# A change to a kernel

A Trainium2 kernel in raw Bass. Each change is traced through the code before it is run; then its result is given, and at the end why.

## The inputs

From the reference program:

~~~python
D_MODEL = 1024
BATCH = 1
SEQ = 256
DEPTH = 2
GRID_W = 64
RMS_EPS = 1e-6
NA_HEADS = 8
NA_HEAD_DIM = 64
NA_WIDTH = NA_HEADS * NA_HEAD_DIM
NA_KR = 8
NA_KC = 16
NA_QC = 16
NA_KCB = 2 * NA_QC
NA_NCB = GRID_W // NA_QC
FN_GROUPS = 8
FN_GROUP_DIM = 64
FN_WIDTH = FN_GROUPS * FN_GROUP_DIM
EVEN_IN = 3 * NA_WIDTH + FN_WIDTH
EVEN_MIX = NA_WIDTH + FN_WIDTH
ML_HEADS = 8
ML_QK_DIM = 64
ML_V_DIM = 128
ML_QK_WIDTH = ML_HEADS * ML_QK_DIM
ML_WIDTH = ML_HEADS * ML_V_DIM
ML_CHUNK = 64
ODD_IN = 2 * ML_QK_WIDTH + 2 * ML_WIDTH + 4 * ML_HEADS
MOE_GROUPS = 4
MOE_EXPERTS_PER_GROUP = 8
MOE_EXPERTS = MOE_GROUPS * MOE_EXPERTS_PER_GROUP
MOE_TOP_K = 2
MOE_FF = 512
MOE_BLOCK = 256
N_EVEN = (DEPTH + 1) // 2
N_ODD = DEPTH // 2
kernel_name = 'hybrid_natten_fnet_mlstm_hmoe_encoder'
_drawn_inputs = setup_inputs
def setup_inputs(seed: int = 0) -> dict:
    key = jax.random.key(seed)
    ks = jax.random.split(key, 21)
    nrm = lambda k, shape, scale: scale * jax.random.normal(k, shape, jnp.float32)
    gate_base = jnp.asarray([0.0, 3.0, 0.0, 3.0], jnp.float32)[None, :, None]
    od_gate_bias = (gate_base + nrm(ks[9], (N_ODD, 4, ML_HEADS), 0.1)).reshape(N_ODD, 4 * ML_HEADS)
    return {
        'x': nrm(ks[0], (BATCH, SEQ, D_MODEL), 1.0),
        'ev_norm': 1.0 + nrm(ks[1], (N_EVEN, D_MODEL), 0.05),
        'ev_w_in': nrm(ks[2], (N_EVEN, D_MODEL, EVEN_IN), D_MODEL ** -0.5),
        'ev_q_gain': 1.0 + nrm(ks[3], (N_EVEN, NA_HEAD_DIM), 0.05),
        'ev_k_gain': 1.0 + nrm(ks[4], (N_EVEN, NA_HEAD_DIM), 0.05),
        'ev_rel_bias': nrm(ks[5], (N_EVEN, NA_HEADS, 2 * NA_KR - 1, 2 * NA_KC - 1), 0.1),
        'ev_w_out': nrm(ks[6], (N_EVEN, EVEN_MIX, D_MODEL), EVEN_MIX ** -0.5),
        'od_norm': 1.0 + nrm(ks[7], (N_ODD, D_MODEL), 0.05),
        'od_w_in': nrm(ks[8], (N_ODD, D_MODEL, ODD_IN), D_MODEL ** -0.5),
        'od_gate_bias': od_gate_bias,
        'od_h_gain': 1.0 + nrm(ks[10], (N_ODD, ML_WIDTH), 0.05),
        'od_w_out': nrm(ks[11], (N_ODD, ML_WIDTH, D_MODEL), ML_WIDTH ** -0.5),
        'moe_norm': 1.0 + nrm(ks[12], (DEPTH, D_MODEL), 0.05),
        'moe_w_rg': nrm(ks[13], (DEPTH, D_MODEL, MOE_GROUPS), D_MODEL ** -0.5),
        'moe_b_rg': nrm(ks[14], (DEPTH, MOE_GROUPS), 0.01),
        'moe_w_re': nrm(ks[15], (DEPTH, D_MODEL, MOE_EXPERTS), D_MODEL ** -0.5),
        'moe_b_re': nrm(ks[16], (DEPTH, MOE_EXPERTS), 0.01),
        'moe_w_gate': nrm(ks[17], (DEPTH, MOE_EXPERTS, D_MODEL, MOE_FF), D_MODEL ** -0.5),
        'moe_w_up': nrm(ks[18], (DEPTH, MOE_EXPERTS, D_MODEL, MOE_FF), D_MODEL ** -0.5),
        'moe_w_down': nrm(ks[19], (DEPTH, MOE_EXPERTS, MOE_FF, D_MODEL), MOE_FF ** -0.5),
    }
def setup_inputs(seed=0):
    import zlib
    import numpy as np
    out = dict(_drawn_inputs(seed))
    spreads = {}
    factors = {}
    for name, (base, spread) in spreads.items():
        noise = np.random.default_rng([zlib.crc32(name.encode()), seed]).standard_normal(out[name].shape)
        drawn = base * np.exp(spread * noise) if base else spread * noise
        out[name] = jnp.asarray(drawn.astype(out[name].dtype))
    for name, factor in factors.items():
        out[name] = (out[name] * factor).astype(out[name].dtype)
    return out
~~~

## The kernel

This version passes the check below. Parts that the changes do not touch are left out, as marked.

~~~python
from contextlib import ExitStack
import numpy as np
import concourse.bass as bass
from concourse import mybir
P = 128
F32 = mybir.dt.float32
I32 = mybir.dt.int32
ALU = mybir.AluOpType
ACT = mybir.ActivationFunctionType
AX = mybir.AxisListType.X
ENG = mybir.EngineType
D = 1024
T = 256
TT = T // P
DC = D // P
# ... lines 16 to 32 left out
CAP = P // QUAD
# ... lines 34 to 45 left out
C_IDENT = 0
C_TRI = C_IDENT + P
# ... lines 48 to 54 left out
C0_CH = C0_SEQ + TT * 2 * HALF
C0_MASK = C0_CH + 3 * P
C0_SIZE = C0_MASK + GRID_W
C1_MASK = 0
C1_SEL = C1_MASK + 3 * T
C1_SIZE = C1_SEL + HEADS * P
QK_SCALE = (1.0, 64 ** -0.5)
def shape_constants():
    common = np.zeros((P, C_COMMON), np.float32)
    p = np.arange(P)
    common[:, C_IDENT:C_TRI] = np.eye(P)
    common[:, C_TRI:C_ONES] = p[:, None] < p[None, :]
    common[:, C_ONES:C_SLOTID] = 1.0
    common[:, C_SLOTID:C_RANKW] = np.arange(T + CAP)
    common[:, C_RANKW:C_THR] = (EXPERTS - np.arange(EXPERTS)) / (2 * EXPERTS)
    common[:, C_THR:C_COMMON] = CAP * np.arange(1, MAX_ROUNDS + 1) + 0.5
    l0 = np.zeros((P, C0_SIZE), np.float32)
    t = np.arange(T)
    ang = 2 * np.pi * ((t[:, None] * t[None, 0:HALF]) % T) / T
    norm = 1.0 / np.sqrt(T * 64)
    seq = np.concatenate([np.cos(ang), np.sin(ang)], axis=1) * norm
    l0[:, C0_SEQ:C0_CH] = seq.reshape(TT, P, 2 * HALF).transpose(1, 0, 2).reshape(P, -1)
    c = np.arange(64)
    ang = 2 * np.pi * ((c[:, None] * c[None, :]) % 64) / 64
    for j, m in enumerate((np.cos(ang), -np.sin(ang), np.sin(ang))):
        for g in range(2):
            o = C0_CH + j * P + 64 * g
            l0[64 * g:64 * g + 64, o:o + 64] = m
    qc = GRID_W - 1 - p % GRID_W
    lo = np.clip(qc - NA_WIN // 2, 0, GRID_W - NA_WIN)
    kc = np.arange(GRID_W)
    ok = (kc[None, :] >= lo[:, None]) & (kc[None, :] < lo[:, None] + NA_WIN)
    l0[:, C0_MASK:C0_SIZE] = np.where(ok, 0.0, NEG)
    l1 = np.zeros((P, C1_SIZE), np.float32)
    s, tt = p[:, None], t[None, :]
    fw0 = np.where(tt >= s, 0.0, NEG)
    bw1 = np.where(tt <= s + P, 0.0, NEG)
    bw0 = np.where(tt[:, :P] <= s, 0.0, NEG)
    fw1 = np.where(tt[:, :P] >= s, 0.0, NEG)
    l1[:, C1_MASK:C1_SEL] = np.concatenate([fw0, bw1, bw0, fw1], axis=1)
    for h in range(HEADS):
        l1[h % 4 * 32 + h, C1_SEL + h * P:C1_SEL + (h + 1) * P] = 1.0
    return common, l0, l1
# ... lines 98 to 105 stand in the diff
    with ctx:
        def sb(name, width, dt=F32):
            return ctx.enter_context(nc.sbuf_tensor(name, [P, width], dt))
        def sem(name):
            return ctx.enter_context(nc.semaphore(name))
        mem = sb("mem", SLOTS * SLOT + AREA)
        x = sb("x", TT * D)
        g_rows = sb("g_rows", P)
        g_cols = sb("g_cols", G_ROWS)
        g_dealt = sb("g_dealt", 3 * DC)
        cst = sb("cst", C_COMMON)
        w_route = sb("w_route", 2 * DC * ROUTE + CR - ROUTE)
        b_route = sb("b_route", 2 * ROUTE)
        w_gates = sb("w_gates", DC * 32)
        b_gates = sb("b_gates", 32)
        small = sb("small", 96)
        extra_i = sb("items_i", 8, I32)
        psum = ctx.enter_context(nc.psum_tensor("psum", [P, 8, 512], F32))
        def slot(n):
            return mem[:, PLACE[n] * SLOT:(PLACE[n] + 1) * SLOT]
        def carve(at, sizes):
            views, o = {}, 0
            for name, n in sizes:
                views[name] = at[:, o:o + n]
                o += n
            assert o <= at.shape[1], o
            return views
        area = mem[:, SLOTS * SLOT:SLOTS * SLOT + AREA]
        x3 = x[:, :].rearrange("p (t d) -> p t d", t=TT)
        x_in = slot(6)[:, 0:TT * D].rearrange("p (t d) -> p t d", t=TT)
        def g_norm(n):
            return (g_cols[:, G_EV:G_EV + DC], g_dealt[:, 0:DC], g_dealt[:, 2 * DC:3 * DC], g_dealt[:, DC:2 * DC])[n]
        g_moe = (g_norm(1), g_norm(3))
        def xnT_of(n):
            at = area if n % 2 else slot(4) if n == 0 else slot(3)
            return at[:, 0:DC * T].rearrange("p (c t) -> p c t", c=DC)
        ident = cst[:, C_IDENT:C_TRI]
        tri = cst[:, C_TRI:C_ONES]
        ones = cst[:, C_ONES:C_SLOTID]
        slotid = cst[:, C_SLOTID:C_RANKW]
        rankw = cst[:, C_RANKW:C_THR]
        thr = cst[:, C_THR:C_COMMON]
        fold_r = small[:, 40:40 + ROUTE]
        def bank(b):
            return psum[:, b, :]
        def up_bank(e):
# ... lines 152 to 159 stand in the diff
        BANK_C = (4, 2, 4, 6, 4, 6)
        DENSE = {"A": (0, 1, 2, 3, 9, 10), "C": (8, 9, 10, 0, 1, 2, 7, 8)}
        RING = {"B": tuple(range(SLOTS)), "D": (4, 1, 0, 2, 3, 9, 6, 10, 5, 7, 8)}
        landed = [sem(f"landed_{n}") for n in range(SLOTS)]
        used = {ph: sem(f"used_{ph}") for ph in "ABD"}
        total, arrived = [0] * SLOTS, {}
        for ph, n_loads in (("A", n_a), ("B", PIECES), ("C", n_c), ("D", PIECES)):
            for j in range(n_loads):
                if ph in RING and j // 3 == LOOP_AT:
                    continue
                n = DENSE[ph][j] if ph in DENSE else RING[ph][j % SLOTS]
                total[n] += 32 if ph in RING and j == SLOTS else 16
                arrived[ph, j] = (landed[n], total[n])
        def dense_slot(ph, j):
            return slot(DENSE[ph][j])
        def piece_slot(ph, n):
            return slot(RING[ph][n % SLOTS])
        def place(e):
            return e if e < LOOP_AT else e + 1
        def dense_source(ph, j):
            w_in, w_out, order = ((a["ev_w_in"], a["ev_w_out"], range(4)) if ph == "A"
                                  else (a["od_w_in"], a["od_w_out"], ORDER_C))
            w, b = (w_in, order[j]) if j < len(order) else (w_out, j - len(order))
            rows = "(p c) n -> p c n" if ph == "C" and j < len(order) else "(c p) n -> p c n"
            return w[0, :, b * 512:(b + 1) * 512].rearrange(rows, p=P)
        s_load = {n: sem(f"loaded_{n}") for n in
                  ("x", "x_low", "ident", "cst", "lc0", "lc1", "bias", "qkgain", "gains", "gmoe", "route", "gates")}
        s_first = [sem(f"landed_A_first_part_{k}") for k in range(3)]
        s_hd = sem("two_rows_of_last_down_landed")
        s_h3 = sem("third_row_of_last_down_landed")
        s_gh = {ph: sem(f"half_of_first_gate_used_{ph}") for ph in "BD"}
        s_warm = sem("warm_tile_ready")
        s_gr = sem("gains_in_psum")
        s_gc = sem("gains_copied")
        s_x = sem("x_ready")
        s_xd = sem("x_dealt")
        s_ssq = sem("squares_summed")
        s_ms = sem("mean_square_ready")
        s_rt = sem("root_ready")
        s_rs = sem("inv_rms_ready")
        s_xTp = sem("xnT_in_psum")
        s_xTv = sem("xnT_copied")
        s_xTa = sem("xnT_copied_act")
# ... lines 203 to 332 left out
        xc_lo = [xnT_of(2)[:, 0:DC // 2, t * P:(t + 1) * P] for t in range(TT)]
        xc_hi = [xnT_of(2)[:, DC // 2:DC, t * P:(t + 1) * P] for t in range(TT)]
# ... lines 335 to 359 left out
        def acc(g):
            return bank(g).rearrange("p (t n) -> p t n", t=TT), x3[:, :, g * COLS:(g + 1) * COLS]
        def x_by_rows(g):
            q = COLS // DC
            return x3.rearrange("p t (c q) -> p t q c", c=DC)[:, :, g * q:(g + 1) * q, :]
# ... lines 365 to 370 left out
        def _(sp):
            sp.dma_start(ident, a["c_common"][:, C_IDENT:C_TRI]).then_inc(s_load["ident"], 16)
# ... lines 373 to 419 left out
            for n in range(PIECES):
# ... lines 421 to 433 left out
                elif n == 6:
                    sp.wait_ge(s_ssq, 2)
                    sp.wait_ge(s_xTp, 4)
# ... lines 437 to 491 left out
        def _(pool):
# ... lines 493 to 496 left out
            for t in range(TT):
                pool.tensor_copy(x3[:, t].rearrange("p (c q) -> p c q", c=DC),
# ... lines 499 to 550 left out
        def _(act):
# ... lines 552 to 557 left out
            def norm(n):
                for t in range(TT):
# ... lines 560 to 563 left out
                    nc.scalar.activation(SQ[n][:, t * D:(t + 1) * D], (x3 if n else x_in)[:, t], ACT.Square,
# ... lines 565 to 568 left out
            def norm_by_tiles(n):
                act.wait_ge(s_load["gmoe"], 32)
                for t in range(TT):
                    act.wait_ge(s_x, TT * n - 1 + t)
                    nc.scalar.activation(SQ[n][:, t * SQ_STEP:t * SQ_STEP + D], x3[:, t], ACT.Square,
                                         accum_out=small[:, 8 + t:9 + t]).then_inc(s_ssq, 1)
                    act.wait_ge(s_xTp, TURNS_BEFORE[n] + 4 * t + 4)
                    nc.scalar.copy(xnT_of(n)[:, 6:8, t * P:(t + 1) * P],
# ... lines 577 to 631 left out
            for k, name in enumerate(("ev_q_gain", "ev_k_gain")):
                for half in range(2):
                    act.dma_start(small[64 * half:64 * half + 64, k:k + 1],
# ... lines 635 to 729 left out
            def h_squares(h):
                act.wait_ge(s_hb, 2 * (h + 1))
                for t in range(TT):
                    o = (h % 4 * TT + t) * P
                    nc.scalar.activation(C["squares"][:, o:o + P], h_c[:, t, h * ML_DV:(h + 1) * ML_DV],
                                         ACT.Square, accum_out=C["st"][:, 64 + 8 * t + h:65 + 8 * t + h]).then_inc(s_hsq, 1)
            def h_roots(h):
                act.wait_ge(s_hms, h + 1)
                nc.scalar.activation(h_stats(80, h), h_stats(80, h), ACT.Sqrt).then_inc(s_hrt, 1)
            def copy_hT(h):
                act.wait_ge(s_hTp, h + 1)
                nc.scalar.activation(mixT_c[:, h, :], bank(2 + h % 2)[:, 0:T], ACT.Copy,
                                     scale=g_cols[:, G_HEADS + h:G_HEADS + h + 1]).then_inc(s_hTa, 1)
            for h in range(HEADS):
                if h == 1:
                    sigmoid(1, 12)
                if h == 3:
                    copy_hT(0)
                forward(h)
                if h:
                    h_roots(h - 1)
                h_squares(h)
                if h == 3:
                    copy_hT(1)
                elif h > 3:
                    copy_hT(h - 2)
            h_roots(HEADS - 1)
            copy_hT(HEADS - 2)
            copy_hT(HEADS - 1)
            moe("D", 1)
            for g in (1, 3):
                act.wait_ge(ms[1]["final_a"], 2 * TT + g // 2 + 1)
                act.dma_start(out[0].rearrange("(t p) d -> p t d", p=P)[:, :, g * COLS:(g + 1) * COLS],
                              acc(g)[1]).then_inc(s_out, 16)
            act.wait_ge(s_out, 64)
        @block.vector
        def _(dve):
            V = nc.vector
            chain = [0]
            def join(n):
                chain[0] += n
                dve.wait_ge(dvc, chain[0])
            def link(ins):
# ... lines 773 to 783 stand in the diff
                if n == 0:
                    for c in range(DC):
                        dve.wait_ge(s_xTp, c // 4 + 1)
                        V.tensor_scalar(xnT_of(0)[:, c, 0:P], bank(c // 4)[:, c % 4 * P:(c % 4 + 1) * P], g_norm(0)[:, c:c + 1],
                                        None, ALU.mult).then_inc(s_xTv, 1)
                    for k in range(2):
                        dve.wait_ge(s_xTp, TT + k + 1)
                        V.tensor_tensor(xnT_of(0)[:, 4 * k:4 * k + 4, P:T], bank(2 + k).rearrange("p (c t) -> p c t", c=4),
# ... lines 792 to 804 stand in the diff
            def inv_rms(t):
                return small[:, 14 + t:15 + t]
            def root(t):
                return small[:, 12 + t:13 + t]
            def inv_square(t):
                return small[:, 16 + t:17 + t]
            def add_out(ph, nb, t):
                q = 512 // DC
                dve.wait_ge(s_proj[ph], 2 * t + nb + 1)
                dst = x3[:, t].rearrange("p (c q) -> p c q", c=DC)[:, :, nb * q:(nb + 1) * q]
                V.tensor_tensor(dst, dst, bank(4 + 2 * nb + t).rearrange("p (q c) -> p c q", c=DC),
                                ALU.add).then_inc(dvc, 1)
                join(1)
                if nb:
                    dve.sem_inc(s_x, 1)
            def moe(ph, l):
                s = ms[l]
                st = M["st"]
                n = 2 * l + 1
                lg = L3[:, :, 0:GROUPS]
                gm = st[:, 8:10]
                gmb = gm.unsqueeze(2).broadcast_to([P, TT, GROUPS])
                ge = st[:, 0:8].rearrange("p (t g) -> p t g", t=TT)
                w = [M["work"][:, j * 64:(j + 1) * 64] for j in range(8)]
                w4 = [v.rearrange("p (t g e) -> p t g e", t=TT, g=GROUPS) for v in w]
                w3 = [v.rearrange("p (t e) -> p t e", t=TT) for v in w]
                g1 = w[7][:, 0:8].rearrange("p (t g) -> p t g", t=TT)
                g2 = w[1][:, 0:8].rearrange("p (t g) -> p t g", t=TT)
                oh = [M["oh"][:, j * 64:(j + 1) * 64].rearrange("p (t e) -> p t e", t=TT) for j in range(2)]
                m3 = M["mask"].rearrange("p (t e) -> p t e", t=TT)
                best = [M["work"][:, 8 * j:8 * j + 8] for j in range(4)]
                key = M["work"][:, 16:32].rearrange("p (t k) -> p t k", t=TT)
                def copy_tile(t):
                    for p in range(3):
                        dve.wait_ge(s_xTp, TURNS_BEFORE[n] + 4 * t + p + 1)
                        V.tensor_copy(xnT_of(n)[:, 2 * p:2 * p + 2, t * P:(t + 1) * P],
                                      bank(p).rearrange("p (c t) -> p c t", c=2)[:, :, t * P:(t + 1) * P]).then_inc(s_xTv, 1)
                def mean_square(t):
                    dve.wait_ge(s_ssq, 2 * n + t + 1)
                    V.tensor_scalar(small[:, 10 + t:11 + t], small[:, 8 + t:9 + t], 1.0 / D, EPS, ALU.mult, ALU.add).then_inc(s_ms, 1)
                def copy_parts(t):
                    dve.wait_ge(s_lp, TT * l + t + 1)
                    V.tensor_copy(parts_m, bank(6)[:, t * P:(t + 1) * P]).then_inc(s_lpc, 1)
# ... lines 848 to 908 left out
                def select(q):
                    for t in range(TT):
                        for k in range(QUAD):
# ... lines 912 to 914 left out
                            ins = V.tensor_scalar(Ss_m[:, t, k], slotid[:, 0:CAP], rk3[:, t, e:e + 1], inv_rms(t),
                                                  ALU.is_equal, ALU.mult)
                            if e in (QUAD * q + QUAD - 1, STATIC - 1):
                                ins.then_inc(s["sel"], 1)
# ... lines 919 to 1000 left out
            dve.wait_ge(s_load["ident"], 16)
            V.tensor_tensor(fold_r, ident[:, 0:ROUTE], ident[:, CR:CR + ROUTE], ALU.add).then_inc(s_gc, 1)
            dve.wait_ge(s_gc, 1)
            norm(0)
            x1 = [xnT_of(0)[:, 0:DC // 2, t * P:(t + 1) * P] for t in range(TT)]
            x2 = [xnT_of(0)[:, DC // 2:DC, t * P:(t + 1) * P] for t in range(TT)]
            dve.wait_ge(s_xTv, DC + 2)
# ... lines 1008 to 1089 left out
                src = mbank(6 + c).rearrange("p (c t) -> p c t", c=2)
                dst = mixT_a[:, HP + 2 * c:HP + 2 * c + 2]
                V.tensor_copy(dst[:, :, 0:HALF], src[:, :, 0:HALF])
                V.tensor_copy(dst[:, :, HALF:T][:, :, ::-1], src[:, :, HALF:T]).then_inc(s_f2c, 1)
            row_max(0)
            row_max(1)
            inv_sum(0)
            row_max(2)
            inv_sum(1)
            row_max(3)
            row_max(4)
            inv_sum(2)
            copy_f2(0)
            row_max(5)
            inv_sum(3)
            copy_f2(1)
            row_max(6)
            inv_sum(4)
            row_max(7)
            copy_o(0)
            inv_sum(5)
            copy_o(1)
            inv_sum(6)
            inv_sum(7)
            copy_o(2)
            copy_o(3)
            moe("B", 0)
            norm(2)
            st = C["st"]
            def qk_sum(b, t, b_, add, n):
                dve.wait_ge(s_pp, 7 + n)
                V.scalar_tensor_tensor(qkT_c[:, 4 * b:4 * b + 4, t * P:(t + 1) * P], bank(b_).rearrange("p (c t) -> p c t", c=4),
                                       QK_SCALE[b], qkT_c[:, 4 * b:4 * b + 4, add * P:(add + 1) * P],
                                       ALU.mult, ALU.add).then_inc(s_cd, 1)
            def og_sum(t, k, b_, add, n):
                dve.wait_ge(s_pp, 14 + n)
                V.scalar_tensor_tensor(og[:, t, k * 512:(k + 1) * 512], bank(b_), inv_rms(t), add,
                                       ALU.mult, ALU.add).then_inc(s_cd, 1)
            def v_sum(t, k, b_, add, n):
                dve.wait_ge(s_pp, 14 + n)
                V.scalar_tensor_tensor(ve[:, t, 4 * k:4 * k + 4, 0:ML_DV], bank(b_).rearrange("p (h e) -> p h e", h=4),
                                       inv_square(t), ve[:, add[0], 4 * add[1]:4 * add[1] + 4, 0:ML_DV],
                                       ALU.mult, ALU.add).then_inc(s_cd, 1)
# ... lines 1133 to 1139 stand in the diff
            dve.wait_ge(s_cx, 2)
            V.tensor_tensor(XC[3], xc_hi[0], XC[1], ALU.subtract).then_inc(s_cx, 1)
            V.tensor_tensor(XC[2], xc_lo[0], xc_lo[1], ALU.subtract).then_inc(s_cx, 1)
            dve.wait_ge(*arrived["C", 1])
            V.tensor_tensor(TC3, w_k[:, hi], w_k[:, lo], ALU.subtract).then_inc(s_ts, 1)
            dve.wait_ge(s_ts, 5)
            dve.wait_ge(*arrived["C", 0])
            V.tensor_tensor(w_k[:, lo], TC3, w_q[:, lo], ALU.add).then_inc(s_ts, 1)
            dve.wait_ge(s_gp, 1)
            V.tensor_copy(C["parts"], mbank(7)[:, 0:T]).then_inc(s_gpc, 1)
            dve.wait_ge(s_r1, 4)
            qk_sum(0, 0, 1, 1, 2)
            dve.wait_ge(s_ts, 6)
            V.tensor_tensor(w_q[:, hi], w_q[:, hi], w_k[:, lo], ALU.subtract).then_inc(s_ts, 1)
            qk_sum(1, 1, 7, 0, 4)
            dve.wait_ge(s_gt, 1)
            dve.wait_ge(s_load["gates"], 32)
            for t in range(TT):
                V.scalar_tensor_tensor(gtok[:, t], mbank(6)[:, t * 32:(t + 1) * 32], inv_rms(t), b_gates[:, :],
                                       ALU.mult, ALU.add).then_inc(dvc, 1)
            join(2)
            f4 = gtok.rearrange("p t (d k h) -> p t d k h", d=2, k=2)
            for t in range(TT):
                f = f4[:, t, :, 1, :]
                V.scalar_tensor_tensor(gw[:, 0, t], f, -1.0, f, ALU.mult, ALU.max).then_inc(dvc, 1)
                V.tensor_scalar(gw[:, 2, t], f, 0.0, None, ALU.min).then_inc(dvc, 1)
            join(4)
            dve.sem_inc(s_gab, 1)
            for t in range(TT):
                V.tensor_copy(ve[:, t, :, ML_DV:VE], inv_rms(t).unsqueeze(2).broadcast_to([P, HEADS, 1])).then_inc(s_gtk, 1)
            qk_sum(0, 1, 5, 1, 5)
            V.tensor_tensor(w_q[:, lo], w_k[:, hi], w_k[:, lo], ALU.subtract).then_inc(s_ts, 1)
            dve.wait_ge(s_gex, 1)
            V.tensor_scalar(gw[:, 1], gw[:, 1], 1.0, None, ALU.add).then_inc(s_gp1, 1)
            dve.wait_ge(s_gln, 1)
            for t in range(TT):
                V.tensor_tensor(f4[:, t, :, 1, :], gw[:, 2, t], gw[:, 1, t], ALU.subtract).then_inc(dvc, 1)
            join(2)
            for t in range(TT):
                V.tensor_copy(g4_c[:, t, :, :, 0:HEADS], gtok[:, t].rearrange("p (j h) -> p j h", j=4).unsqueeze(2)
                              .broadcast_to([P, 4, 4, HEADS])).then_inc(s_gtk, 1)
            qk_sum(1, 0, 6, 0, 3)
            dve.wait_ge(s_cd, 3)
# ... lines 1183 to 1269 left out
            dve.wait_ge(s_r1, 8)
            v_sum(0, 0, 1, (0, 1), 7)
            dve.wait_ge(s_cg, 3)
            V.tensor_tensor(w_v0[:, hi], w_v0[:, hi], w_v1[:, lo], ALU.subtract).then_inc(s_ts, 1)
            v_sum(1, 0, 2, (1, 0), 8)
            v_sum(0, 1, 2, (0, 1), 8)
            weigh(0)
            dve.wait_ge(s_cd, 14)
            v_sum(1, 1, 3, (1, 0), 9)
            weigh(1)
            weigh(2)
            weigh(3)
            v_sum(1, 0, 3, (1, 0), 10)
            og_sum(1, 1, 2, og[:, 1, 512:1024], 11)
            for h in range(HEADS):
                if h == 1:
                    dve.wait_ge(s_cd, 10)
                    og_sum(0, 1, 2, og[:, 0, 512:1024], 12)
                elif h == 2:
                    v_sum(1, 1, 3, (1, 1), 13)
                elif h == 3:
                    v_sum(0, 1, 3, (0, 1), 14)
                inv_den(h)
                if h:
                    h_mean_squares(h - 1)
                both_ways(h)
                if h:
                    h_normed(h - 1)
                if h in (1, 2):
                    weigh(2 * h + 2)
                    weigh(2 * h + 3)
            h_mean_squares(HEADS - 1)
            h_normed(HEADS - 1)
            moe("D", 1)
        @block.tensor
        def _(pe):
            def mm(out_, lhsT, rhs, start=True, stop=True):
                return nc.tensor.matmul(out_, lhsT, rhs, start=start, stop=stop)
            def two_chunks_T(to, p, src):
                for c in range(2):
                    for t in range(TT):
                        k = 2 * p + c
# ... lines 1312 to 1326 stand in the diff
                w = dense_slot(ph, j).rearrange("p (c n) -> p c n", c=DC)
                for t in range(TT):
                    for c in range(DC):
                        if t == 0 and chunk0 is not None:
                            pe.wait_ge(chunk_sem, chunk0 + c + 1)
                        if midway is not None and t == 0 and c == DC // 2:
                            midway()
                        last = mm(bank(b0 + t), lhs[:, c, t * P:(t + 1) * P], w[:, c, :], c == 0, c == DC - 1)
                last.then_inc(used[ph], 1)
            def first_x_T(t):
                pe.wait_ge(s_load["x_low" if t else "x"], 16)
                for c in range(DC):
                    ins = nc.tensor.transpose(bank(2 * t + c // 4)[:, c % 4 * P:(c % 4 + 1) * P],
                                              x_in[:, t, c * P:(c + 1) * P], ident)
                    if c % 4 == 3:
                        ins.then_inc(s_xTp, 1)
            def first_block(b0):
                w = dense_slot("A", 0).rearrange("p (c n) -> p c n", c=DC)
                first_x_T(0)
                for t in range(TT):
                    for c in range(DC):
                        if t == 0:
                            pe.wait_ge(s_xTv, c + 1)
                            if c % 2 == 0:
                                pe.wait_ge(*((s_first[c // 2], 16) if c < 6 else arrived["A", 0]))
                        elif c % 4 == 0:
                            pe.wait_ge(s_xTv, DC + c // 4 + 1)
                        last = mm(bank(b0 + t), xnT_of(0)[:, c, t * P:(t + 1) * P], w[:, c, :], c == 0, c == DC - 1)
                        if t == 0 and c == 4:
                            first_x_T(1)
                last.then_inc(used["A"], 1)
            def logit_parts(l, t):
                n = 2 * l + 1
                pe.wait_ge(s_rw, 2)
                pe.wait_ge(s_gc, 2)
                for c in range(DC):
                    if c == 6:
                        pe.wait_ge(s_xTa, n - 1 + t + 1)
                    elif c % 2 == 0:
                        pe.wait_ge(s_xTv, COPIES_BEFORE[n] + 3 * t + c // 2 + 1)
                    o = c % 2 * CR
                    w = w_route[:, (l * DC + c) * ROUTE:(l * DC + c) * ROUTE + CR]
                    last = mm(bank(6)[o:o + CR, t * P:(t + 1) * P], w, xnT_of(1)[:, c, t * P:(t + 1) * P], c < 2, c >= DC - 2)
# ... lines 1370 to 1379 left out
            def moe(ph, l):
                s = ms[l]
                x_T_tile(2 * l + 1, 1)
# ... lines 1383 to 1386 left out
                x_runs = x3.rearrange("p t (c q) -> p t c q", c=DC)
                def x_to_sum(g):
                    return mm(bank(g).rearrange("p (t q c) -> p t c q", t=TT, c=DC), ident,
                              x_runs[:, :, :, g * q_g:(g + 1) * q_g])
                def half_to_sum(g, t):
                    return nc.tensor.matmul(bank(g)[:, t * COLS:(t + 1) * COLS].rearrange("p (q c) -> p c q", c=DC), ident,
                                            x_runs[:, t, :, g * q_g:(g + 1) * q_g], start=t == 0, stop=True, skip_group_check=True)
                def gather_first(t):
                    pe.wait_ge(s["sel"], TT * QUADS * l + t + 1)
                    for half in (1, 0):
                        for c in range(4):
                            last = nc.tensor.matmul(bank(6 + half)[:, c * P:(c + 1) * P],
                                                    x3[:, t, (4 * half + c) * P:(4 * half + c + 1) * P],
# ... lines 1400 to 1414 left out
                def gather(out_, c, rhs):
                    for t in range(TT):
                        last = mm(out_, x3[:, t, c * P:(c + 1) * P], rhs[t], t == 0, t == TT - 1)
# ... lines 1418 to 1448 left out
                def gates_T():
                    for t in range(TT):
                        last = nc.tensor.transpose(bank(6)[:, t * P:(t + 1) * P],
                                                   M["Gs"][:, t * P:(t + 1) * P], ident)
# ... lines 1453 to 1462 left out
                def gather_quad(q):
                    pe.wait_ge(s["sel"], TT * (QUADS * l + q + 1))
                    for half in (1, 0):
                        if half == 0:
                            pe.wait_ge(s["gtc"], STATIC * l + QUAD * q)
                        for c in range(4 * half, 4 * half + 4):
                            last = gather(bank(6 + half)[:, c % 4 * P:(c % 4 + 1) * P], c,
# ... lines 1470 to 1535 left out
            pe.wait_ge(s_load["ident"], 16)
            pe.wait_ge(s_load["gains"], 32)
            nc.tensor.transpose(mbank(3)[:, 0:G_ROWS], g_rows[0:G_ROWS, :], ident[0:G_ROWS, 0:G_ROWS]).then_inc(s_gr, 1)
            first_block(4)
            dense_block("A", 1, xnT_of(0), 6)
            pe.wait_ge(s_gc, 1)
            pe.wait_ge(s_xTv, DC + 2)
            x_lo = [xnT_of(0)[:, 0:DC // 2, t * P:(t + 1) * P] for t in range(TT)]
            x_hi = [xnT_of(0)[:, DC // 2:DC, t * P:(t + 1) * P] for t in range(TT)]
# ... lines 1545 to 1612 left out
            def probs_T(h):
# ... lines 1614 to 1616 left out
                for kt in range(TT):
                    for qt in range(TT):
                        last = nc.tensor.transpose(mbank(4 + h % 2)[:, kt * T + qt * P:kt * T + (qt + 1) * P],
                                                   P_a[:, h % 4, qt, kt * P:(kt + 1) * P], ident)
# ... lines 1621 to 1630 left out
                return last
            fourier = tuple(range(HP, DC))
            scores(0)
            seq_dft(0)
            seq_dft(1)
            scores(1)
            seq_dft(2)
            seq_dft(3)
            scores(2)
            probs_T(0)
            channel_dft(0)
            channel_dft(1)
            probs_T(1)
            scores(3)
            channel_dft(2)
            channel_dft(3)
            probs_T(2)
            probs_T(3)
            times_v(0)
            out_rows(0, 0, fourier)
            probs_T(4)
            out_rows(0, 1, fourier)
            probs_T(5)
            times_v(1)
            out_rows(1, 0, fourier)
            probs_T(6)
            times_v(2)
            out_rows(1, 1, fourier)
            probs_T(7)
            pe.wait_ge(s_o, HP - 1)
            out_rows(0, 0, range(HP - 1))
            out_rows(1, 0, range(HP - 1))
            times_v(HP - 1)
            out_rows(0, 1, range(HP - 2))
            pe.wait_ge(s_o, HP)
            out_rows(0, 0, (HP - 1,)).then_inc(s_proj["A"], 1)
            out_rows(1, 0, (HP - 1,)).then_inc(s_proj["A"], 1)
            out_rows(0, 1, (HP - 2,))
            x_T_tile(1, 0)
            out_rows(0, 1, (HP - 1,)).then_inc(s_proj["A"], 1)
            logit_parts(0, 0)
            out_rows(1, 1, (0,))
            fold_parts(0, 0)
# ... lines 1674 to 1680 stand in the diff
                w = ws.rearrange("p (c n) -> p c n", c=DC // 2)
                for c in chunks:
                    for k in range(4):
                        last = nc.tensor.matmul(bank(b_)[:, k * P:(k + 1) * P], w[:, c, k * P:(k + 1) * P], xs[:, c, :],
                                                start=first and c == 0 and k == 0, stop=True, skip_group_check=True)
                return last
            pe.wait_ge(*arrived["C", 0])
            for half, w_half, x_half in ((0, w_q[:, lo], xc_lo[0]), (1, w_q[:, hi], xc_hi[0])):
# ... lines 1689 to 1695 stand in the diff
            last.then_inc(s_gp, 1)
            def add_gate_parts():
                pe.wait_ge(s_gpc, 1)
                for t in range(TT):
                    last = mm(mbank(6)[:, t * 32:(t + 1) * 32], C["parts"][:, t * P:(t + 1) * P], C["fold"])
                last.then_inc(s_gt, 1)
            pe.wait_ge(*arrived["C", 1])
            pe.wait_ge(s_cx, 4)
            turned(6, w_k[:, hi], XC[3], True).then_inc(s_pp, 1)
            add_gate_parts()
            pe.wait_ge(s_ts, 5)
            turned(7, TC3, XC[2], True).then_inc(s_pp, 1)
            pe.wait_ge(s_ts, 6)
            turned(5, w_k[:, lo], XC[1], True).then_inc(s_pp, 1)
            pe.wait_ge(s_ts, 7)
            pe.wait_ge(s_cd, 2)
            turned(7, w_q[:, hi], xc_hi[1], False).then_inc(s_pp, 1)
            pe.wait_ge(s_ts, 8)
            pe.wait_ge(s_cd, 3)
            turned(5, w_q[:, lo], XC[0], False).then_inc(s_pp, 1)
            pe.wait_ge(s_gtk, 4)
            for j in range(4):
                for t in range(TT):
                    last = nc.tensor.transpose(mbank(6 + j // 2)[:, (j % 2) * T + t * P:(j % 2) * T + (t + 1) * P],
                                               C["g4"][:, (t * 4 + j) * P:(t * 4 + j + 1) * P], ident)
                if j % 2:
                    last.then_inc(s_gTp, 1)
            pe.wait_ge(s_r1, 4)
            pe.wait_ge(s_cd, 1)
            pe.wait_ge(*arrived["C", 2])
            product(0, xc_lo[0], w_g0[:, lo], True).then_inc(s_pp, 1)
            product(1, xc_hi[0], w_g0[:, hi], True).then_inc(s_pp, 1)
            pe.wait_ge(s_cx, 4)
            pe.wait_ge(s_r1, 6)
            pe.wait_ge(s_ts, 10)
            product(0, XC[1], w_g1[:, lo], True).then_inc(s_pp, 1)
            def ml_scores(p):
                if p >= 2:
                    pe.wait_ge(s_ws, 4 * (p - 1))
                for st_ in range(TT):
                    for h in (2 * p, 2 * p + 1):
                        r = slice(64 * (h % 2), 64 * (h % 2) + 64)
                        last = mm(mbank(h % 4)[:, st_ * T:(st_ + 1) * T], qkT_c[r, 4 + p, st_ * P:(st_ + 1) * P],
# ... lines 1739 to 1748 left out
            for k, src in enumerate((a_c, E_c)):
                for d in range(2):
                    for t in range(TT):
                        o = ((k * 2 + d) * TT + t) * 8
                        last = nc.tensor.transpose(mbank(6)[:, o:o + 8], src[0:8, d, t * P:(t + 1) * P], ident[0:8, 0:8])
# ... lines 1754 to 1789 left out
                mm(fb[:, 0:VE], w[:, 0:P], v[0])
                mm(fb[:, VE:2 * VE], w[:, P:T], v[0], True, False)
                mm(fb[:, VE:2 * VE], w[:, 2 * T + P:3 * T], v[1], False, True)
                mm(bb[:, 0:VE], w[:, 2 * T:2 * T + P], v[0], True, False)
                mm(bb[:, 0:VE], w[:, T:T + P], v[1], False, True)
                mm(bb[:, VE:2 * VE], w[:, T + P:2 * T], v[1]).then_inc(s_nu, 1)
            def head_T(h):
                pe.wait_ge(s_hn, 2 * (h + 1))
                if h < 2:
                    pe.wait_ge(s_cd, 21)
                else:
                    pe.wait_ge(s_hTa, h - 1)
                for t in range(TT):
                    last = nc.tensor.transpose(bank(2 + h % 2)[:, t * P:(t + 1) * P],
                                               h_c[:, t, h * ML_DV:(h + 1) * ML_DV], ident)
                last.then_inc(s_hTp, 1)
            def project(h, t, blocks=range(2)):
                if h == 0 and t == 0:
                    pe.wait_ge(*arrived["C", 6])
                    pe.wait_ge(*arrived["C", 7])
                    pe.wait_ge(s_ws, 2 * HEADS)
                pe.wait_ge(s_hTa, h + 1)
                for nb in blocks:
                    w = dense_slot("C", 6 + nb).rearrange("p (c n) -> p c n", c=DC)
                    last = mm(bank(4 + 2 * nb + t), mixT_c[:, h, t * P:(t + 1) * P], w[:, h, :], h == 0, h == HEADS - 1)
                    if h == HEADS - 1:
                        last.then_inc(s_proj["C"], 1)
            pe.wait_ge(s_cg, 1)
            pe.wait_ge(s_cd, 15)
            product(2, XC[0], w_g1[:, lo], True).then_inc(s_pp, 1)
            numerators(0)
            pe.wait_ge(s_cd, 18)
            product(2, XC[3], w_g1[:, hi], False).then_inc(s_pp, 1)
            numerators(1)
            ml_scores(2)
            pe.wait_ge(s_cg, 4)
            pe.wait_ge(s_cd, 17)
            product(3, XC[0], w_v1[:, lo], True).then_inc(s_pp, 1)
            numerators(2)
            ml_scores(3)
            pe.wait_ge(s_cd, 20)
            product(3, XC[3], w_v1[:, hi], False).then_inc(s_pp, 1)
            numerators(3)
# ... lines 1833 to 1840 stand in the diff
            head_T(6)
            project(5, 0)
            project(1, 1, (0,))
            head_T(7)
            project(6, 0)
            project(7, 0)
            project(2, 1, (0,))
            x_T_tile(3, 0)
            project(3, 1, (0,))
            project(4, 1, (0,))
            logit_parts(1, 0)
            project(5, 1, (0,))
            fold_parts(1, 0)
            project(6, 1, (0,))
            project(7, 1, (0,))
            for h in range(3):
                project(h, 1, (1,))
            first_rank(1)
            for h in range(3, HEADS):
                project(h, 1, (1,))
            moe("D", 1)
_INS = ['x', 'ev_norm', 'ev_w_in', 'ev_q_gain', 'ev_k_gain', 'ev_rel_bias', 'ev_w_out',
        'od_norm', 'od_w_in', 'od_gate_bias', 'od_h_gain', 'od_w_out',
        'moe_norm', 'moe_w_rg', 'moe_b_rg', 'moe_w_re', 'moe_b_re', 'moe_w_gate', 'moe_w_up', 'moe_w_down']
def kernel(**inputs):
    import numpy as _np
    import concourse.bacc as _bacc
    from concourse import mybir as _mybir
    from concourse.bass_utils import run_bass_kernel_spmd as _run
    nc = _bacc.Bacc("TRN2", target_bir_lowering=False, num_devices=1)
    arrays, args = {}, {}
    given = {name: _np.ascontiguousarray(inputs[name]) for name in _INS}
    given.update(zip(("c_common", "c_layer0", "c_layer1"), shape_constants()))
    for name, arr in given.items():
        arrays[f"in_{name}"] = arr
        args[name] = nc.dram_tensor(f"in_{name}", arr.shape, _mybir.dt.from_np(arr.dtype), kind="ExternalInput").ap()
    out = nc.dram_tensor("out_0", (1, T, D), _mybir.dt.float32, kind="ExternalOutput").ap()
    build(nc, args, out)
    r = _run(nc, [arrays], core_ids=[0])
    return r.results[0]["out_0"]
~~~

## The check

Each version is built for the chip and then run in the instruction-level simulator with its race detector on. The run must end, and the outputs must be finite and agree with the reference within bounds. A version can fail by a data race, a semaphore race, a deadlock, NaN or inf, wrong values, a read of memory that it has not written, or a refusal by the build. The simulator fills memory that was never written with NaN and refuses most reads of bytes that still belong to an earlier tile.

## Change 1, to the kernel above

~~~diff
--- before.py
+++ after.py
@@ -98,8 +98,8 @@
 AREA = 4128
 SQ_STEP = D + 32
 NORMS_BEFORE = (0, 1, 3, 4)
-TURNS_BEFORE = (0, 4, 12, 16)
-COPIES_BEFORE = (0, 10, 16, 24)
+TURNS_BEFORE = (0, 4, 12, 20)
+COPIES_BEFORE = (0, 10, 16, 32)
 PLACE = (0, 1, 2, 3, 4, 5, 8, 9, 6, 10, 7)
 def build(nc, a, out):
     ctx = ExitStack()
@@ -152,8 +152,11 @@
             return 7 if e == STATIC - 1 else 4
         def mbank(b):
             return psum[:, (b + 4) % 8, :]
-        def xT_bank(n, p):
-            return bank(p + 4 if n == 2 else p)
+        def turned_to(n, t, c):
+            if n == 2:
+                return bank(4 + 2 * t + c // 4)[:, c % 4 * P:(c % 4 + 1) * P]
+            o = (c % 2 * TT + t) * P
+            return bank(c // 2)[:, o:o + P]
         n_a = 4 + 2
         n_c = 6 + 2
         ORDER_C = (0, 1, 4, 5, 2, 3)
@@ -773,11 +776,11 @@
                 ins.then_inc(dvc, 1)
                 join(1)
             def norm(n):
-                def copy_bank(p):
-                    dve.wait_ge(s_xTp, TURNS_BEFORE[n] + p + 1)
+                def copy_bank(p, t):
+                    dve.wait_ge(s_xTp, TURNS_BEFORE[n] + 4 * t + p // 2 * 2 + 2)
                     for k in range(2):
                         c = 2 * p + k
-                        V.tensor_scalar(xnT_of(n)[:, c, :], xT_bank(n, p)[:, k * T:(k + 1) * T], g_norm(n)[:, c:c + 1],
+                        V.tensor_scalar(xnT_of(n)[:, c, t * P:(t + 1) * P], turned_to(n, t, c), g_norm(n)[:, c:c + 1],
                                         None, ALU.mult).then_inc(s_xTv, 1)
                 if n == 2:
                     dve.wait_ge(s_load["gmoe"], 32)
@@ -792,13 +795,13 @@
                                         g_norm(0)[:, 4 * k:4 * k + 4].unsqueeze(2).broadcast_to([P, 4, P]),
                                         ALU.mult).then_inc(s_xTv, 1)
                 else:
-                    copy_bank(0)
-                    copy_bank(1)
+                    for p in range(4):
+                        copy_bank(p, 0)
                 dve.wait_ge(s_ssq, 2 * (n + 1))
                 V.tensor_scalar(small[:, 10:12], small[:, 8:10], 1.0 / D, EPS, ALU.mult, ALU.add).then_inc(s_ms, 1)
                 if n == 2:
-                    copy_bank(2)
-                    copy_bank(3)
+                    for p in range(4):
+                        copy_bank(p, 1)
                 dve.wait_ge(s_rt, NORMS_BEFORE[n] + 1)
                 V.reciprocal(small[:, 14:16], small[:, 12:14]).then_inc(s_rs, 1)
                 dve.wait_ge(s_rs, NORMS_BEFORE[n] + 1)
@@ -1133,7 +1136,7 @@
             V.reduce_sum(C["fold"], ident.rearrange("p (g n) -> p n g", g=4), AX)
             V.tensor_tensor(small[:, 16:18], small[:, 14:16], small[:, 14:16], ALU.mult).then_inc(s_r2, 1)
             link(V.memset(C["g4"], 0.0))
-            dve.wait_ge(s_xTv, COPIES_BEFORE[2] + DC)
+            dve.wait_ge(s_xTv, COPIES_BEFORE[2] + 2 * DC)
             V.tensor_tensor(XC[0], xc_lo[1], xc_hi[1], ALU.add).then_inc(s_cx, 1)
             dve.wait_ge(s_cx, 1)
             V.tensor_tensor(XC[1], XC[0], xc_lo[0], ALU.subtract).then_inc(s_cx, 1)
@@ -1312,15 +1315,11 @@
                         last = nc.tensor.transpose(to[:, (2 * c + t) * P:(2 * c + t + 1) * P],
                                                    src[:, t, k * P:(k + 1) * P], ident)
                 return last
-            def x_T(n):
-                for t in range(TT):
-                    x_T_tile(n, t, n % 2 or t)
-            def x_T_tile(n, t, tell=True):
+            def x_T_tile(n, t):
                 pe.wait_ge(s_x, TT * n - 1 + t)
                 for c in range(DC):
-                    o = (c % 2 * TT + t) * P
-                    ins = nc.tensor.transpose(xT_bank(n, c // 2)[:, o:o + P], x3[:, t, c * P:(c + 1) * P], ident)
-                    if tell and c % 2:
+                    ins = nc.tensor.transpose(turned_to(n, t, c), x3[:, t, c * P:(c + 1) * P], ident)
+                    if c % 2:
                         ins.then_inc(s_xTp, 1)
             def dense_block(ph, j, lhs, b0, chunk0=None, chunk_sem=s_xTv, midway=None):
                 pe.wait_ge(*arrived[ph, j])
@@ -1674,7 +1673,7 @@
             out_rows(1, 1, range(1, HP - 1))
             out_rows(1, 1, (HP - 1,)).then_inc(s_proj["A"], 1)
             moe("B", 0)
-            x_T(2)
+            x_T_tile(2, 0)
             pe.wait_ge(s_load["gates"], 32)
             wg = w_gates[:, :].rearrange("p (c n) -> p c n", c=DC)
             def turned(b_, ws, xs, first, chunks=range(DC // 2)):
@@ -1689,7 +1688,10 @@
                 for c in range(DC // 2):
                     pe.wait_ge(s_xTv, COPIES_BEFORE[2] + half * 4 + c + 1)
                     last = turned(half, w_half, x_half, True, (c,))
+                    if half == 0 and c == 0:
+                        x_T_tile(2, 1)
                 last.then_inc(s_pp, 1)
+            pe.wait_ge(s_xTv, COPIES_BEFORE[2] + 2 * DC)
             for c in range(DC):
                 o = c % 4 * 32
                 last = mm(mbank(7)[o:o + 32, 0:T], wg[:, c, :], xnT_of(2)[:, c, :], c < 4, c >= 4)
@@ -1833,8 +1835,8 @@
             head_T(0)
             head_T(1)
             for h in range(4, HEADS):
+                project(h - 4, 0)
                 numerators(h)
-                project(h - 4, 0)
                 head_T(h - 2)
             project(4, 0)
             project(0, 1, (0,))
~~~

### Trace

1. Hunks in order.
 - Constants: `TURNS_BEFORE[3]` goes from 16 to 20, and `COPIES_BEFORE[3]` from 24 to 32 (bases for s_xTp and s_xTv).
 - `xT_bank` becomes `turned_to(n, t, c)`. For n=2, tile 0 goes to banks 4,5 and tile 1 to banks 6,7.
 - `copy_bank(p, t)`: 128-column copies, new s_xTp thresholds.
 - norm(2): four pairs of tile 0, then mean square, then four pairs of tile 1.
 - The DVE wait before XC[0] becomes `+ 2 * DC`.
 - `x_T` is removed, and `x_T_tile` loses `tell`.
 - PE: `x_T(2)` becomes `x_T_tile(2, 0)`.
 - PE: `x_T_tile(2, 1)` sits inside the first `turned` loop, and a full s_xTv wait is added before the gate matmuls.
 - PE tail: `project(h - 4, 0)` moves ahead of `numerators(h)`.

2. Do the s_xTp totals match? `first_x_T` gives two per tile, 4 in all. Norm 1 gives four per tile through `if c % 2`, reaching 12. Norm 2 now tells on both tiles: 16 after tile 0, 20 after tile 1. Formerly `n % 2 or t` silenced tile 0, hence 16. Norm 3 starts at 20, which is the new constant, and `copy_tile`, `norm_by_tiles` use the table.

3. The s_xTv totals: norm 0 gives DC + 2 = 10. Norm 1 gives three per tile, 16. Norm 2 gives 4 pairs × 2 chunks × 2 tiles = 16, so 32. `logit_parts(1, t)` reads `COPIES_BEFORE[3]` = 32. These agree.

4. Do the copies wait for the right transposes, and does PE keep out of a bank being read?
 - Tile 0, p=0 and 1: 12 + 0 + 0 + 2 = 14, reached at c=3, when all four chunks of bank 4 are written. p=2 and 3: 16, reached at c=7, all of bank 5.
 - Tile 1: 18 covers bank 6, 20 covers bank 7.
 - PE writes bank 5 while DVE reads bank 4, and banks 6,7 while DVE reads 4,5. The Trainium skill's PSUM page makes two engines in one bank and quadrant a collision; rounding p to `p // 2 * 2` waits for the whole bank, so none arises.

5. Addresses. For c=5, t=1: bank 4+2+1 = 7, columns 128:256. The copy reads the same view and writes `xnT_of(2)[:, 5, 128:256]`. The operand is a [128,128] PSUM input with a [P,1] SBUF scalar, legal on VectorE. Odd n keeps `bank(c // 2)` and offset `(c % 2 * TT + t) * P`, which is what `copy_tile` expects. The source line of the ACT copy of chunks 6:8 is left out.

6. Do early consumers see tile 0 only? `turned(0, w_q[:, lo], xc_lo[0])` waits 17..20, namely tile 0 chunks 0..3. Half 1 waits 21..24, chunks 4..7 of `xc_hi[0]`. Both views are `t = 0`. Gate matmuls read all 256 columns, and the added wait for 32 precedes them. XC[0] reads tile 1 after its own wait for 32. Every later use of XC follows s_cx.

7. Is bank 0 free when `turned(0, ..., (0,))` writes it before `x_T_tile(2, 1)` has waited for s_x ≥ 4? `acc(g)` puts the MoE sum of both tiles in bank g, so tile 1's half of bank 0 could still be awaiting its read. The write waits for s_xTv ≥ 17, set by a DVE copy in norm(2), issued after the whole of `moe("B", 0)` on DVE. ScalarE and VectorE queues are strict FIFO by the skill's PSUM page, so DVE's own reads of bank 0 precede that copy. If ACT made that read, DVE's queue order alone would not order it. The final adds are left out; the tail shows ACT sending groups 1 and 3 behind `final_a`, suggesting those banks are ACT's. Banks 1 and 3 are written only after `x_T_tile(2, 1)`, hence after s_x ≥ 4. No printed line shows ACT reading bank 0, so this stays a residual doubt.

8. Does the interposed transpose spoil the accumulation in bank 0? `start` is set for c=0, k=0 only. The tile 1 transposes touch banks 6 and 7, and `first_mm` clears bits only in its own bank. `last` in the loop is not changed by the call, so s_pp still rises by one per half.

9. Can norm(2) deadlock? DVE copies tile 0 (needs x_T_tile(2,0)), waits s_ssq ≥ 6 (ACT squares, which need x), then waits s_xTp 18. PE reaches tile 1 after `arrived["C", 0]` and s_xTv 17, the first copy of tile 0. No cycle appears. A cycle would need the C-0 load or the gates load to wait for a tile-1 result such as s_rs; those loads are partly left out, and nothing printed says so.

10. Slot 3 and banks 4..7: the first tile-0 write comes after PE's `moe("B", 0)` and s_x ≥ 3, as tile 0's transposes did before into all four banks. Tile 1 only comes later. Bank 6 is reused by `turned(6, ...)` after s_cx ≥ 4, which follows the DVE copies; bank 7 waits s_ts 5, also after them; bank 5 likewise.

11. Callers of the removed names: `x_T_tile(1, 0)`, `x_T_tile(2 * l + 1, 1)` and `x_T_tile(3, 0)` all pass two arguments. No printed line still uses `xT_bank` or `x_T(`.

12. Tail reorder: can `project(0, 0)` wait for something that numerators(4) feeds?
 - s_ws ≥ 16: weigh(6) and weigh(7) run at the end of DVE's h=2, which needs heads up to 2; ml_scores(3) and numerators(3) are already issued.
 - s_hTa ≥ 1: `copy_hT(0)` stands before `forward(3)` on ACT and needs `head_T(0)`, issued before the loop.
 - project(1, 0), before numerators(5): `copy_hT(1)` ends ACT's h=3, which needs head 3 only, and head_T(1) is issued.
 - project(2, 0), before numerators(6): `copy_hT(2)` ends ACT's h=4 after `h_squares(4)`, needing numerators(4), which is issued; head_T(2) needs h_normed(2) in DVE's h=3.
 - project(3, 0), before numerators(7): `copy_hT(3)` at h=5 needs numerators(5), issued, and head_T(3), issued.
 All close.

13. Banks in the tail: project(., 0) uses 4 and 6. Numerators 5..7 already ran in the old order while those groups were open. Whether numerators(3) or (4) uses other banks rests on the left-out `fb`/`bb` lines; scores hold 4..7 up to s_ws and products hold 2,3, so 0 and 1 are what remains. `head_T` uses 2,3 and keeps its waits. The loads C 6 and C 7 are waited for as before, only one numerators call earlier.

14. Weighing: counts, thresholds, bank ownership and both PE orders hold. The riskiest new access is the first `turned` write into bank 0 before s_x ≥ 4; the s_xTv wait of 17, with DVE's program order after `moe("B", 0)`, closes it provided DVE reads that bank. The forecast is a pass, with the left-out final adds and load waits as the remaining risk; a data race on bank 0 would come next.

Verdict before the run: it passes the check (chance of passing: 80 in 100).

### Result

The version passed the check.

## Why change 1 passed

A near version failed with a data race:

~~~text
PsumBankConflict: PSUM bank conflict (core 0): DVE READ(psum) and the earlier PE WRITE(psum) both use PSUM bank 4, partitions 0-31, and nothing orders them: the earlier instruction is PE instruction #2327 and engine DVE is only synchronized with PE instructions through #2325.
Prior Instruction I-5889 :  PE Matmult out=[dt.float32@psum_set+2432:[[4096, 128], [1, 128]]] in=[dt.float32@cst_set:[[712, 128], [1, 128]], dt.float32@x_set+384:[[2048, 128], [1, 128]]] start_tensor_calc=True stop_tensor_calc=True is_transpose=True tile_size=(128, 128) tile_position=(0, 0)  update:S[xnT_in_psum]++1
[cut]
~~~

From that version to this one:

~~~diff
--- before.py
+++ after.py
@@ -778,5 +778,5 @@
             def norm(n):
                 def copy_bank(p, t):
-                    dve.wait_ge(s_xTp, TURNS_BEFORE[n] + 4 * t + p + 1)
+                    dve.wait_ge(s_xTp, TURNS_BEFORE[n] + 4 * t + p // 2 * 2 + 2)
                     for k in range(2):
                         c = 2 * p + k
~~~

The tightest place is the handover from PE to DVE while a tile is still being transposed. `turned_to` packs four chunks of one tile into one bank: for `n == 2`, chunks 0 to 3 of tile 0 fill bank 4, yet PE raises `s_xTp` after every second chunk. The rule is in the PSUM page: TensorE writing and VectorE reading one bank and quadrant at once is a collision, even at different columns. The first copy must therefore wait for the whole bank.

`TURNS_BEFORE[n] + 4 * t + p // 2 * 2 + 2`, with `TURNS_BEFORE[2]` at 12, gives 14, 16, 18 and 20 for banks 4, 5, 6 and 7, each reached by the last transpose into that bank.

The near version used `p + 1`, so the first copy waited for 13, reached at chunk 1. The message fits exactly: DVE is synchronized through #2325, and #2327 writes `psum_set+2432`, which is 4 × 512 + 384, the fourth chunk of bank 4, read from `x_set+384`. That is chunk 3 of tile 0, two transposes later.

Before change 1, `p + 1` was sound because `xT_bank` gave each pair of chunks its own bank and only tile 1's transposes raised the semaphore.

On a chip. No chip run of this version is shown, and a pass in the simulator leaves that open.

The trace in hindsight. The forecast was right. Step 4 decided it: it recomputed 14, 16, 18 and 20 and named the rounding as what prevents a collision, which the near run confirms. The pass settles, for the simulator, the doubt of step 7 over bank 0, the left-out load waits of step 9 and the bank use in step 13. Step 7 rested on the unprinted final adds, and step 13 inferred the numerators' banks from what remained, since the `fb` and `bb` definitions are left out. Step 14 named the bank 0 write as the riskiest access, while the near version failed at bank 4.

To carry over. When a change repacks transposes so that several signalled pairs share one PSUM bank, and PE does not wait for the reader between those pairs, recompute each reader's wait so that it covers the last write into the whole bank, not just the columns it reads.
